# A change to a kernel

A Trainium2 kernel in raw Bass. Each change is traced through the code before it is run; then its result is given, and at the end why.

## The inputs

From the reference program:

~~~python
D_MODEL = 1024
BATCH = 1
SEQ = 512
DEPTH = 1
D_MIX = D_MODEL
D_ATTN = D_MIX // 2
D_CONV = D_MIX - D_ATTN
N_HEADS = 8
HEAD_DIM = D_ATTN // N_HEADS
CONV_WIDTH = 3
MOBA_BLOCK = 256
MOBA_TOPK = 3
Q_CHUNK = 64
ROPE_THETA = 10000.0
EPS = 1e-6
NEG = -1e30
kernel_name = "hymba_moba_shortconv_adaln_block"
_drawn_inputs = setup_inputs
def setup_inputs(seed: int = 0) -> dict:
    key = jax.random.key(seed)
    ks = jax.random.split(key, 13)
    d_in_cols = 4 * D_ATTN + 4 * D_CONV
    x = jax.random.normal(ks[0], (BATCH, SEQ, D_MODEL), jnp.float32)
    c = jax.random.normal(ks[1], (BATCH, D_MODEL), jnp.float32)
    offsets = jax.random.randint(ks[2], (BATCH, 1), 0, 1024, dtype=jnp.int32)
    positions = jnp.arange(SEQ, dtype=jnp.int32)[None, :] + offsets
    w_ada = jax.random.normal(ks[3], (D_MODEL, 3 * D_MODEL), jnp.float32) * (0.5 * D_MODEL ** -0.5)
    b_ada = 0.01 * jax.random.normal(ks[4], (3 * D_MODEL,), jnp.float32)
    g_norm = 1.0 + 0.02 * jax.random.normal(ks[5], (D_MODEL,), jnp.float32)
    w_in = jax.random.normal(ks[6], (D_MODEL, d_in_cols), jnp.float32) * D_MODEL ** -0.5
    w_conv = jax.random.normal(ks[7], (CONV_WIDTH, D_CONV), jnp.float32) * CONV_WIDTH ** -0.5
    g_attn_out = 1.0 + 0.02 * jax.random.normal(ks[8], (D_ATTN,), jnp.float32)
    g_conv_out = 1.0 + 0.02 * jax.random.normal(ks[9], (D_CONV,), jnp.float32)
    w_out = jax.random.normal(ks[10], (D_MIX, D_MODEL), jnp.float32) * D_MIX ** -0.5
    g_final = 1.0 + 0.02 * jax.random.normal(ks[11], (D_MODEL,), jnp.float32)
    return {"x": x, "c": c, "positions": positions, "w_ada": w_ada, "b_ada": b_ada,
            "g_norm": g_norm, "w_in": w_in, "w_conv": w_conv, "g_attn_out": g_attn_out,
            "g_conv_out": g_conv_out, "w_out": w_out, "g_final": g_final}
def setup_inputs(seed=0):
    import zlib
    import numpy as np
    out = dict(_drawn_inputs(seed))
    spreads = {}
    factors = {'b_ada': 6.272, 'g_norm': 7.543, 'g_attn_out': 8.0, 'g_conv_out': 8.0, 'g_final': 2.824}
    for name, (base, spread) in spreads.items():
        noise = np.random.default_rng([zlib.crc32(name.encode()), seed]).standard_normal(out[name].shape)
        drawn = base * np.exp(spread * noise) if base else spread * noise
        out[name] = __import__('jax').numpy.asarray(drawn.astype(out[name].dtype))
    for name, factor in factors.items():
        out[name] = (out[name] * factor).astype(out[name].dtype)
    return out
~~~

## The kernel

This version passes the check below. Parts that the changes do not touch are left out, as marked.

~~~python
import concourse.bass as bass
from concourse import mybir
from contextlib import ExitStack
F32 = mybir.dt.float32
F32R = mybir.dt.float32r
I32 = mybir.dt.int32
ALU = mybir.AluOpType
ACT = mybir.ActivationFunctionType
P = 128
BANK = 512
HD = 64
TAPS = 3
EPS = 1e-6
MASKED = 1e30
PI = 3.141592653589793
TWO_PI_INV = 1.0 / (2.0 * PI)
# ... lines 17 to 23 stand in the diff
W_CONV0, W_ATTN0, NSLOT = NU, NU + 4, NU + 8
HEAD_W = 896
def two_pi_pieces(bits, low):
    pieces, rest, unit = [], 2.0 * PI, 2.0 ** (3 - bits)
    while unit >= low:
        piece = int(rest / unit) * unit
# ... lines 30 to 32 left out
        unit /= 2.0 ** bits
    return pieces
def build(nc, x, c, pos, prm_d, ada_d, whead_d, wslots_d, gfin_d, out):
    S, D = x.shape
    KT, TT, NP = D // P, S // P, 4
    assert S == BANK and KT == 8 and TT == 4 and D == 2 * BANK
# ... lines 39 to 47 left out
    with ExitStack() as ctx:
# ... lines 49 to 60 left out
        def sem(name):
            return ctx.enter_context(nc.semaphore(name))
# ... lines 63 to 68 left out
        w_hi = [at(f"w_hi{i}", base + 8192 * i, [D], F32R) for i in range(6)]
# ... lines 70 to 76 left out
        x2 = at("x2", base, [TT, D])
        ang, turns = at("ang", base + 4096, [TT, 32]), at("turns", base + 4096 + 512, [TT, 32])
        posf = at("posf", base + 4096 + 1024, [TT])
        sin_k, cos_k = at("sin_k", base + 8192, [TT, P]), at("cos_k", base + 10240, [TT, P])
# ... lines 81 to 86 left out
        diag = at("diag", base, [TT, P])
# ... lines 88 to 90 left out
        xt = at("xt", base, [TT, D])
# ... lines 92 to 108 left out
        ident, ones = sb("ident", [P]), sb("ones", [P])
        base = cursor[0]
        gate = sb("gate", [D])
        mod_junk = at("mod_junk", base, [D])
# ... lines 113 to 115 left out
        c_bc = at("c_bc", base, [D])
# ... lines 117 to 121 left out
        ssx, ssx_e, rstd = sb("ssx", [TT]), sb("ssx_e", [TT]), sb("rstd", [TT])
        nhalf = sb("nhalf", [8])
        rmin, psums, prec = sb("rmin", [8]), sb("psums", [8]), sb("prec", [8])
        ssy, rsy = sb("ssy", [2, TT]), sb("rsy", [2, TT])
        ss2, fin_e, fin = sb("ss2", [16]), sb("fin_e", [TT]), sb("fin", [TT])
        assert cursor[0] <= nc.sbuf_usable_end, (cursor[0], nc.sbuf_usable_end)
        ps = ctx.enter_context(nc.psum_tensor("ps", [P, 8 * BANK], F32))
        def bank(b, lo=0, hi=BANK, p0=0, p1=P):
            return ps[p0:p1, b * BANK + lo:b * BANK + hi]
        c_in, pos_in, prm_in, gfin_in = sem("c_in"), sem("pos_in"), sem("prm_in"), sem("gfin_in")
        x_in = [sem(f"x_in{m}") for m in range(TT)]
        a0_in = [sem(f"a0_in{i}") for i in range(2)]
        ada_in = [sem(f"ada_in{i}") for i in range(4)]
        raw_in = [sem(f"raw_in{i}") for i in range(3)]
        x2_in, out_done = [sem(f"x2_in{m}") for m in range(TT)], sem("out_done")
# ... lines 137 to 147 stand in the diff
                                                   sem("qk_lo"))
        scores, row_min, exps, rec_ok, p_norm = sem("scores"), sem("row_min"), sem("exps"), sem("rec_ok"), sem("p_norm")
        p_tr, p_hi, p_lo, pv_out = sem("p_tr"), sem("p_hi"), sem("p_lo"), sem("pv_out")
        y_tmp, y_attn, za_ok, ya_gated = sem("y_tmp"), sem("y_attn"), sem("za_ok"), sem("ya_gated")
        c_copy, u_ok, tap_ok, y_conv = sem("c_copy"), sem("u_ok"), sem("tap_ok"), sem("y_conv")
        zc_ok, yc_gated = sem("zc_ok"), sem("yc_gated")
        READ_BY = {"C": c_copy, "H": u_ok, "B": y_conv, "ZC": zc_ok, "ZA": za_ok}
        sq_ok = [sem("sqc_ok"), sem("sqa_ok")]
        sq_add = [sem("sqc_add"), sem("sqa_add")]
        ssq_out, ssq_ok, rs_ok, diag_ok, bc_out = (sem("ssq_out"), sem("ssq_ok"), sem("rs_ok"), sem("diag_ok"),
                                                   sem("bc_out"))
        y_norm, y_hi, y_lo = sem("y_norm"), sem("y_hi"), sem("y_lo")
        gcol_ok, gdiag_ok, gate_bc, gate_ok = sem("gcol_ok"), sem("gdiag_ok"), sem("gate_bc"), sem("gate_ok")
        acc_out, om_ok, x2_ok, x2_sq, x2_g = sem("acc_out"), sem("om_ok"), sem("x2_ok"), sem("x2_sq"), sem("x2_g")
        fin_sum, fin_rs, fin_left, fin_right = sem("fin_sum"), sem("fin_rs"), sem("fin_left"), sem("fin_right")
        def raw_place(r):
            return raw[r % 3], raw_in[r % 3], 16 * (r // 3 + 1)
        def slot_place(n):
            if n >= W_ATTN0:
                return wa_hi[:, n - W_ATTN0, :], wa_lo[:, n - W_ATTN0, :]
# ... lines 168 to 181 left out
        angle_steps = 1 + 2 + len(pieces) + 3
        block = ctx.enter_context(nc.Block())
        @block.sync
        def _(sp):
            def load_raw(r, src, wide):
                dst, arrived, _ = raw_place(r)
                if 3 <= r < KT + 3:
                    sp.wait_ge(hw_lo, r - 2)
                elif r >= KT + 3:
                    sp.wait_ge(s_lo, r - KT - 2)
                sp.dma_start(dst[:, 0:wide], src).then_inc(arrived, 16)
            def load_ada(j):
                dst, arrived, _ = ada_place(j)
                if j >= 4:
                    sp.wait_ge(mod_step, 2 * ((j - 4 if j < 10 else j - 2) + 1))
                sp.dma_start(dst[:, :, :], ada_d[j]).then_inc(arrived, 16)
            sp.dma_start(crow[0:1, :], c).then_inc(c_in, 16)
            sp.dma_start(posi[:, :], pos).then_inc(pos_in, 16)
            sp.dma_start(prm[:, :], prm_d).then_inc(prm_in, 16)
            for m in range(TT):
                sp.dma_start(xt[:, m, :], x[m * P:(m + 1) * P, :]).then_inc(x_in[m], 16)
                if m % 2:
                    sp.dma_start(ada[0][:, m // 2, :], ada_d[0, :, m // 2, :]).then_inc(a0_in[m // 2], 16)
            for j in range(KT):
                load_raw(j, whead_d[j], HEAD_W)
# ... lines 207 to 223 stand in the diff
                sp.dma_start(out[m * P:(m + 1) * P, :], x2[:, m, :]).then_inc(out_done, 16)
            sp.wait_ge(out_done, 16 * TT)
        @block.scalar
# ... lines 227 to 239 stand in the diff
                    act.wait_ge(x_sq, m)
                nc.scalar.activation(x_junk[:, :], xt[:, m, :], ACT.Square, scale=D ** -0.5,
                                     accum_out=ssx[:, m:m + 1]).then_inc(x_sq, 1)
            def head_w(j):
                src, arrived, count = raw_place(j)
                act.wait_ge(arrived, count)
                if j >= 4:
                    act.wait_ge(chunk_done, j - 3)
                nc.scalar.activation(w_hi[j % 4][:, 0:HEAD_W], src[:, 0:HEAD_W], ACT.Copy).then_inc(hw_hi, 1)
            def slot(n):
                src, arrived, count = raw_place(KT + n)
                act.wait_ge(arrived, count)
                if 2 <= n < 5:
                    act.wait_ge(chunk_done, n + 3)
                elif n == 5:
                    act.wait_ge(head_out, 7)
                elif n >= W_ATTN0:
                    act.wait_ge(unit_out, NU)
# ... lines 258 to 270 stand in the diff
                    act.wait_ge(hlo_ok, j - 1)
                nc.scalar.activation(h32[:, j % 2], bank(0), ACT.Identity, scale=gs[:, j:j + 1],
                                     bias=sh[:, j:j + 1]).then_inc(h_ok, 1)
                act.wait_ge(h_ok, j + 1)
                nc.scalar.activation(h_hi[:, j], h32[:, j % 2], ACT.Copy).then_inc(hhi_ok, 1)
                if j >= KT - 2:
                    slot(j - (KT - 2))
            def q_high(p):
                act.wait_ge(rope_r, 2 * p + 1)
                act.wait_ge(scores, 6 * p)
                for h in range(2):
                    nc.scalar.activation(q_hi[:, h], rq[:, :], ACT.Copy, scale=prm[:, C_QM + h:C_QM + h + 1]
                                         ).then_inc(q_split, 1)
            def k_high(p):
                act.wait_ge(rope_r, 2 * p + 2)
                act.wait_ge(scores, 6 * p)
                nc.scalar.activation(k_hi[:, :], rk[:, :], ACT.Copy).then_inc(k_split, 1)
            def value_high(m):
                act.wait_ge(head_out, 3 + m)
                nc.scalar.activation(v2[:, m, :, 0:HD], bank(V_BANK[m]).rearrange("p (h d) -> p h d", d=HD),
                                     ACT.Copy).then_inc(v_hi, 1)
            def copy_c(p):
                if p == 0:
                    act.wait_ge(head_out, 7)
# ... lines 295 to 297 left out
                nc.scalar.activation(cz[:, :], bank(7 if p == 0 else U[f"C{p}"] % 2), ACT.Copy).then_inc(c_copy, 1)
# ... lines 299 to 311 left out
            def probs_high(p, h):
                act.wait_ge(p_tr, 2 * p + h + 1)
                act.wait_ge(pv_out, 2 * p + h)
                nc.scalar.activation(pt_hi[:, :], ps[:, TB:TB + TRI], ACT.Copy).then_inc(p_hi, 1)
            def other_half(p, h):
                act.wait_ge(pv_out, 2 * p + h + 1)
                act.wait_ge(y_attn, 2 * p)
                src = bank(2, p0=64, p1=128) if h == 0 else bank(3, p0=0, p1=64)
                nc.scalar.activation(ytmp[64 * h:64 * h + 64, :], src, ACT.Copy).then_inc(y_tmp, 1)
            def square_y(g, p):
                if g == 0:
                    act.wait_ge(y_conv, p + 1)
                    src = yc[:, :]
                else:
                    act.wait_ge(y_attn, 2 * p + 2)
                    src = ya_raw[:, p]
                if p >= 2:
                    act.wait_ge(sq_add[g], p - 1)
                nc.scalar.activation(sqsum[:, g] if p == 0 else sq[:, g], src, ACT.Square).then_inc(sq_ok[g], 1)
            def y_high(g):
# ... lines 332 to 337 stand in the diff
            q_high(0)
            k_high(0)
            value_high(2)
            value_high(3)
            copy_c(0)
            slot(3)
            slot(4)
            slot(5)
# ... lines 346 to 357 stand in the diff
            probs_high(0, 1)
            slot(9)
            copy_c(1)
            other_half(0, 1)
            square_y(1, 0)
# ... lines 363 to 368 left out
            silu("ZC1")
            slot(13)
            probs_high(1, 0)
            q_high(2)
# ... lines 373 to 375 left out
            k_high(2)
# ... lines 377 to 385 left out
            for i in range(2):
                act.wait_ge(gate_bc, i + 1)
                nc.scalar.activation(gate[:, i * BANK:(i + 1) * BANK], bank(5 + i), ACT.Copy).then_inc(gate_ok, 1)
            square_y(0, 2)
            slot(18)
            q_high(3)
# ... lines 392 to 395 left out
            k_high(3)
# ... lines 397 to 402 left out
            exponents(3, 0)
            slot(22)
            exponents(3, 1)
            slot(23)
            square_y(0, 3)
# ... lines 408 to 426 stand in the diff
                act.wait_ge(x2_ok, e + 1)
                if e:
                    act.wait_ge(x2_sq, e)
                nc.scalar.activation(sq_junk[:, 0:hi - lo], x2[:, m, lo:hi], ACT.Square, scale=D ** -0.5,
                                     accum_out=ss2[:, e:e + 1]).then_inc(x2_sq, 1)
            def scale_left(m):
                act.wait_ge(fin_rs, m + 1)
                act.wait_ge(x2_g, m + 1)
                nc.scalar.activation(x2[:, m, 0:BANK], x2[:, m, 0:BANK], ACT.Copy,
                                     scale=fin[:, m:m + 1]).then_inc(fin_left, 1)
# ... lines 437 to 442 left out
        def _(pool):
            nc.gpsimd.memset(ident[:, :], 0.0).then_inc(pool_step, 1)
# ... lines 445 to 458 left out
            def slot(n):
                src = raw_place(KT + n)[0]
                hi, lo = slot_place(n)
                pool.wait_ge(s_hi, n + 1)
                nc.gpsimd.tensor_tensor(lo, src[:, :], hi.bitcast(F32), ALU.subtract).then_inc(s_lo, 1)
# ... lines 464 to 468 left out
            def y_rstd(g):
                pool.wait_ge(ssq_ok, g + 1)
                nc.gpsimd.tensor_tensor(rsy[:, g, :], ssy[:, g, :], nhalf[:, 0:TT], ALU.pow).then_inc(rs_ok, 1)
            def y_low(g):
                for p in range(NP):
                    pool.wait_ge(y_hi, NP * g + p + 1)
# ... lines 475 to 490 left out
            slot(20)
            add_square(1, 2)
            for n in range(21, 25):
                slot(n)
            y_rstd(0)
# ... lines 496 to 503 stand in the diff
                slot(n)
            y_low(1)
            for m in range(TT):
                pool.wait_ge(x2_sq, 2 * m + 1)
                if m == 0:
                    pool.wait_ge(gfin_in, 16)
                nc.gpsimd.tensor_tensor(x2[:, m, 0:BANK], x2[:, m, 0:BANK], gfin[:, 0:BANK], ALU.mult).then_inc(x2_g, 1)
# ... lines 511 to 514 left out
        def _(dve):
# ... lines 516 to 518 left out
            def step(ins):
                ins.then_inc(angle, 1)
                steps[0] += 1
                dve.wait_ge(angle, steps[0])
            dve.wait_ge(pos_in, 16)
            dve.wait_ge(prm_in, 16)
            nc.vector.tensor_scalar(b1[:, :], prm[:, C_B + KT:C_B + 2 * KT], 1.0, None, ALU.add).then_inc(b1_ok, 1)
            nc.vector.tensor_copy(posf[:, :], posi[:, :]).then_inc(b1_ok, 1)
            dve.wait_ge(b1_ok, 2)
            for m in range(TT):
                ins = nc.vector.tensor_scalar(ang[:, m, :], prm[:, C_INVF:C_INVF + 32], posf[:, m:m + 1], None, ALU.mult)
            step(ins)
            step(nc.vector.tensor_scalar(turns[:, :, :], ang[:, :, :], TWO_PI_INV, ROUND, ALU.mult, ALU.add))
            step(nc.vector.tensor_scalar(turns[:, :, :], turns[:, :, :], ROUND, None, ALU.subtract))
            for piece in pieces:
                step(nc.vector.scalar_tensor_tensor(out=ang[:, :, :], in0=turns[:, :, :], scalar=-piece,
                                                    in1=ang[:, :, :], op0=ALU.mult, op1=ALU.add))
            step(nc.vector.tensor_scalar(ang[:, :, :], ang[:, :, :], PI_BELOW, -PI_BELOW, ALU.min, ALU.max))
            step(nc.vector.scalar_tensor_tensor(out=turns[:, :, :], in0=ang[:, :, :], scalar=-1.0,
                                                in1=ang[:, :, :], op0=ALU.mult, op1=ALU.min))
            nc.vector.tensor_scalar(turns[:, :, :], turns[:, :, :], PI / 2, None, ALU.add).then_inc(angle, 1)
            def mod_half(j, two):
                if j == 0:
                    src = ada[0]
                    dve.wait_ge(a0_in[two], 16)
# ... lines 544 to 554 stand in the diff
                if two == 0:
                    nc.vector.tensor_scalar(gs[:, j:j + 1], acc[:, j, 0:1], b1[:, j:j + 1],
                                            prm[:, C_GN + j:C_GN + j + 1], ALU.add, ALU.mult).then_inc(mod_ok, 1)
                else:
                    nc.vector.tensor_scalar(sh[:, j:j + 1], acc[:, j, 1:2], prm[:, C_B + j:C_B + j + 1], None,
                                            ALU.add).then_inc(mod_ok, 1)
            def scale_x(m):
# ... lines 562 to 581 stand in the diff
                nc.vector.tensor_tensor(h_lo[:, j], h32[:, j % 2], h_hi[:, j].bitcast(F32), ALU.subtract
                                        ).then_inc(hlo_ok, 1)
            def rope(name):
                p, k = int(name[1]), name[0] == "K"
                count = 2 * p + k
                if p == 0:
                    b = 1 + k
                    dve.wait_ge(head_out, 1 + k)
                    dve.wait_ge(trig_ok, 2)
                else:
                    b = U[name] % 2
                    dve.wait_ge(unit_out, U[name] + 1)
                if k:
                    dve.wait_ge(rope_r, count)
                    dve.wait_ge(k_split, p)
                else:
                    dve.wait_ge(q_split, 2 * p)
                to = rk if k else rq
                nc.vector.tensor_tensor(m1[:, :], bank(b), cos_t[:, :], ALU.mult)
                nc.vector.tensor_tensor(m2[0:64, :], bank(b, p0=64, p1=128), sin_t[64:128, :], ALU.mult)
                nc.vector.tensor_tensor(m2[64:128, :], bank(b, p0=0, p1=64), sin_t[0:64, :], ALU.mult).then_inc(rope_m, 1)
                dve.wait_ge(rope_m, count + 1)
                nc.vector.tensor_tensor(to[:, :], m1[:, :], m2[:, :], ALU.add).then_inc(rope_r, 1)
            def q_low(p):
                dve.wait_ge(q_split, 2 * p + 2)
                dve.wait_ge(rope_r, 2 * p + 1)
                for h in range(2):
                    nc.vector.scalar_tensor_tensor(out=q_lo[:, h], in0=rq[:, :], scalar=prm[:, C_QM + h:C_QM + h + 1],
                                                   in1=q_hi[:, h].bitcast(F32), op0=ALU.mult, op1=ALU.subtract
                                                   ).then_inc(qk_lo, 1)
            def k_low(p):
                dve.wait_ge(k_split, p + 1)
                dve.wait_ge(rope_r, 2 * p + 2)
                nc.vector.tensor_tensor(k_lo[:, :], rk[:, :], k_hi[:, :].bitcast(F32), ALU.subtract).then_inc(qk_lo, 1)
# ... lines 616 to 619 left out
            def conv_taps(p):
# ... lines 621 to 628 left out
                for i in range(TAPS):
                    wc = prm[:, C_WC + NP * i + p:C_WC + NP * i + p + 1]
                    if i == 0:
                        ins = nc.vector.tensor_scalar(yc[:, :], u[:, 0:S], wc, None, ALU.mult)
                    else:
                        dve.wait_ge(tap_ok, 3 * p + i)
                        ins = nc.vector.scalar_tensor_tensor(out=yc[:, :], in0=u[:, i:i + S], scalar=wc, in1=yc[:, :],
# ... lines 636 to 646 left out
            def least(p, h):
# ... lines 648 to 651 left out
                for n, i in enumerate(S_ORDER):
# ... lines 653 to 656 left out
                    dve.tensor_tensor_reduce(probs[h][:, a:a + w], mask[:, S - w:S], ps[:, SB + a:SB + a + w], 1.0,
                                             3.0e38, ALU.add, ALU.min, rmin[:, e:e + 1]).then_inc(row_min, 1)
            def normalise(p, h):
                dve.wait_ge(exps, 8 * p + 4 * h + 4)
                nc.vector.reciprocal(prec[:, 4 * h:4 * h + 4], psums[:, 4 * h:4 * h + 4]).then_inc(rec_ok, 1)
                dve.wait_ge(rec_ok, 2 * p + h + 1)
                for n, i in enumerate(S_ORDER):
                    a, w = S_AT[i], P * (i + 1)
                    e = 4 * h + n
                    ins = nc.vector.tensor_scalar(probs[h][:, a:a + w], probs[h][:, a:a + w], prec[:, e:e + 1], None,
                                                  ALU.mult)
                ins.then_inc(p_norm, 1)
            def probs_low(p, h):
                dve.wait_ge(p_hi, 2 * p + h + 1)
                nc.vector.tensor_tensor(pt_lo[:, :], ps[:, TB:TB + TRI], pt_hi[:, :].bitcast(F32), ALU.subtract
                                        ).then_inc(p_lo, 1)
            def join_halves(p, h):
                dve.wait_ge(y_tmp, 2 * p + h + 1)
                a, b = 64 * h, 64 * h + 64
                nc.vector.tensor_tensor(ya_raw[a:b, p], ytmp[a:b, :], bank(2 + h, p0=a, p1=b), ALU.add).then_inc(y_attn, 1)
            def attn_gated(p):
                dve.wait_ge(za_ok, p + 1)
                dve.wait_ge(sq_ok[1], p + 1)
                dve.wait_ge(y_attn, 2 * p + 2)
                nc.vector.scalar_tensor_tensor(out=ya_raw[:, p], in0=ya_raw[:, p], scalar=prm[:, C_GA + p:C_GA + p + 1],
                                               in1=za[:, :], op0=ALU.mult, op1=ALU.mult).then_inc(ya_gated, 1)
            def y_sums(g):
                dve.wait_ge(ssq_out, g + 1)
# ... lines 685 to 695 stand in the diff
                y = group(g)[0][:, p]
                nc.vector.tensor_tensor(y, y, bank((4, 3)[g]), ALU.mult).then_inc(y_norm, 1)
            rope("Q0")
            rope("K0")
            value_low(0)
            value_low(1)
            q_low(0)
            k_low(0)
            value_low(2)
            value_low(3)
            conv_taps(0)
# ... lines 707 to 720 stand in the diff
            mod_half(8, 1)
            join_halves(0, 1)
            mod_half(9, 0)
            attn_gated(0)
            conv_taps(1)
            least(1, 0)
            mod_half(9, 1)
            conv_out(1)
            normalise(1, 0)
            least(1, 1)
            normalise(1, 1)
            conv_gated(1)
            mod_half(10, 0)
            rope("Q2")
            probs_low(1, 0)
            q_low(2)
            rope("K2")
            join_halves(1, 0)
            probs_low(1, 1)
# ... lines 740 to 746 left out
            nc.vector.tensor_tensor(gcol[:, :], acc[:, KT:, :].rearrange("p a b -> p (a b)"),
                                    prm[:, C_B + 2 * KT:C_B + 3 * KT], ALU.add).then_inc(gcol_ok, 1)
            dve.wait_ge(gcol_ok, 1)
            for i in range(KT):
                ins = nc.vector.tensor_scalar(gdiag[:, i, :], ident[:, :], gcol[:, i:i + 1], None, ALU.mult)
            ins.then_inc(gdiag_ok, 1)
            least(2, 0)
            conv_taps(2)
            normalise(2, 0)
            least(2, 1)
            conv_out(2)
            normalise(2, 1)
            rope("Q3")
            q_low(3)
            probs_low(2, 0)
            rope("K3")
            join_halves(2, 0)
            probs_low(2, 1)
            k_low(3)
# ... lines 766 to 768 left out
            conv_taps(3)
            normalise(3, 0)
            least(3, 1)
            conv_out(3)
            normalise(3, 1)
# ... lines 774 to 780 stand in the diff
            for p in range(NP):
                y_scaled(0, p)
# ... lines 783 to 789 stand in the diff
                m, lo, hi, b = PIECES[e]
                dve.wait_ge(acc_out, e + 1)
                if e == 0:
                    dve.wait_ge(gate_ok, 2)
                if e < 2 * TT and e % 2 == 0:
                    dve.wait_ge(x2_in[m], 16)
# ... lines 796 to 798 left out
                nc.vector.tensor_tensor(o, bank(b, 0, hi - lo), gate[:, lo:hi], ALU.mult).then_inc(om_ok, 1)
                dve.wait_ge(om_ok, e + 1)
                nc.vector.tensor_tensor(x2[:, m, lo:hi], x2[:, m, lo:hi], o, ALU.add).then_inc(x2_ok, 1)
            def sum_out(m):
                e = 2 * m
                dve.wait_ge(x2_sq, e + 2)
                src = ss2[:, e + 1:e + 2]
                if m == TT - 1:
                    nc.vector.tensor_scalar(ss2[:, 12:13], ss2[:, e:e + 1], ss2[:, e + 1:e + 2], None, ALU.add
# ... lines 808 to 810 left out
                    nc.vector.tensor_scalar(fin_e[:, m:m + 1], ss2[:, e + 2:e + 3], ss2[:, 12:13], EPS,
                                            ALU.add, ALU.add).then_inc(fin_sum, 1)
                else:
                    nc.vector.tensor_scalar(fin_e[:, m:m + 1], ss2[:, e:e + 1], ss2[:, e + 1:e + 2], EPS,
                                            ALU.add, ALU.add).then_inc(fin_sum, 1)
# ... lines 816 to 830 left out
        def _(pe):
# ... lines 832 to 837 left out
            for i in range(2):
                nc.tensor.matmul(bank(4 + i), ones[0:1, :], crow[0:1, i * BANK:(i + 1) * BANK], start=True, stop=True
                                 ).then_inc(cb_out, 1)
            pe.wait_ge(ident_ok, 1)
            pe.wait_ge(trig_k, 2)
            for b, src in ((2, sin_k), (3, cos_k)):
                for m in range(TT):
                    ins = nc.tensor.transpose(bank(b, m * P, (m + 1) * P), src[:, m, :], ident[:, :])
            ins.then_inc(trig_tr, 1)
            def x_tile(j):
                if j:
# ... lines 849 to 855 stand in the diff
                i = j % 4
                for b, col in ((1, 0), (2, P)):
                    cols = slice(col, col + P)
                    yield bank(b), w_hi[i][:, cols], w_lo[i][:, cols], h_hi[:, j], h_lo[:, j], True
                for m in range(TT):
                    t = slice(m * P, (m + 1) * P)
                    yield (bank(V_BANK[m]), h_hi[:, j, t], h_lo[:, j, t], w_hi[i][:, 2 * P:2 * P + BANK],
                           w_lo[i][:, 2 * P:2 * P + BANK], False)
# ... lines 864 to 870 stand in the diff
                    pe.wait_ge(cb_ok, 2)
                for o, a_hi, _, b_hi, _, _ in head_operands(j):
                    nc.tensor.matmul(o, a_hi, b_hi, start=(j == 0), stop=False)
                pe.wait_ge(hw_lo, j + 1)
                if j == KT - 1:
                    pe.wait_ge(hlo_ok, j + 1)
                    for o, a_hi, a_lo, b_hi, b_lo, _ in head_operands(j):
                        nc.tensor.matmul(o, a_hi, b_lo, start=False, stop=False)
                        ins = nc.tensor.matmul(o, a_lo, b_hi, start=False, stop=True)
                        ins.then_inc(head_out, 1)
# ... lines 881 to 887 left out
                for o, a_hi, a_lo, b_hi, b_lo, channel_rows in head_operands(j):
                    if channel_rows:
                        ins = nc.tensor.matmul(o, a_hi, b_lo, start=False, stop=False)
                    else:
                        ins = nc.tensor.matmul(o, a_lo, b_hi, start=False, stop=False)
                ins.then_inc(chunk_done, 1)
# ... lines 894 to 898 left out
            def unit(name):
                n = U[name]
                hi, lo = slot_place(n)
                pe.wait_ge(s_lo, n + 1)
                if n == 0:
                    pe.wait_ge(h_ok, KT)
                elif n == 1:
                    pe.wait_ge(rope_m, 1)
                else:
                    pe.wait_ge(*emptied(n - 2))
                for k in range(KT):
                    cols = slice(k * P, (k + 1) * P)
                    ins = mm3(bank(n % 2), hi[:, cols], lo[:, cols], h_hi[:, k], h_lo[:, k], k == 0, k == KT - 1)
                ins.then_inc(unit_out, 1)
            def score(p, h):
                pe.wait_ge(qk_lo, 3 * p + 3)
                if h:
                    pe.wait_ge(row_min, 8 * p + 4)
                elif p:
                    pe.wait_ge(y_attn, 2 * p)
                else:
                    pe.wait_ge(rope_m, 2)
                    pe.wait_ge(v_lo, 2)
                for n, i in enumerate(S_ORDER):
                    w = P * (i + 1)
                    o = ps[:, SB + S_AT[i]:SB + S_AT[i] + w]
                    t = slice(i * P, (i + 1) * P)
                    nc.tensor.matmul(o, q_hi[:, h, t], k_lo[:, 0:w], start=True, stop=False)
                    nc.tensor.matmul(o, q_lo[:, h, t], k_hi[:, 0:w], start=False, stop=False)
                    ins = nc.tensor.matmul(o, q_hi[:, h, t], k_hi[:, 0:w], start=False, stop=True)
                    if n:
                        ins.then_inc(scores, 1)
            def transpose_probs(p, h):
# ... lines 932 to 939 left out
                for i in range(TT):
                    for j in range(i + 1):
                        a = S_AT[i] + j * P
                        o = TB + T_AT[j] + (i - j) * P
                        ins = nc.tensor.transpose(ps[:, o:o + P], probs[h][:, a:a + P], ident[:, :])
                ins.then_inc(p_tr, 1)
            def values(p, h):
                pe.wait_ge(p_lo, 2 * p + h + 1)
                pe.wait_ge(row_min, 8 * p + 8)
                for j in range(TT):
                    for n, pt in enumerate((pt_lo, pt_hi)):
                        ins = nc.tensor.matmul(bank(2 + h, j * P, BANK), v2[:, j, 2 * p + h, :],
# ... lines 952 to 954 left out
            def gate_rows():
                pe.wait_ge(gdiag_ok, 1)
                pe.wait_ge(p_lo, 4)
                for i in range(2):
                    for j in range(4):
                        ins = nc.tensor.matmul(bank(5 + i, j * P, (j + 1) * P), ones[:, :], gdiag[:, 4 * i + j, :],
                                               start=True, stop=True)
                    ins.then_inc(gate_bc, 1)
            def y_squares(g):
                b = (4, 3)[g]
                pe.wait_ge(sq_ok[g], NP)
                pe.wait_ge(sq_add[g], NP - 2)
                if g == 0:
                    pe.wait_ge(row_min, 8 * NP)
                else:
                    pe.wait_ge(y_attn, 2 * NP)
                for m in range(TT):
                    t = slice(m * P, (m + 1) * P)
                    nc.tensor.matmul(bank(b, m, m + 1), sqsum[:, g, t], ones[:, 0:1], start=True, stop=False)
                    ins = nc.tensor.matmul(bank(b, m, m + 1), sq[:, g, t], ones[:, 0:1], start=False, stop=True)
                ins.then_inc(ssq_out, 1)
            def y_rows(g):
                b = (4, 3)[g]
                pe.wait_ge(diag_ok, g + 1)
                for m in range(TT):
                    ins = nc.tensor.matmul(bank(b, m * P, (m + 1) * P), ones[:, :], diag[:, m, :], start=True, stop=True)
                ins.then_inc(bc_out, 1)
            def project(g, e, pairs=range(4)):
# ... lines 983 to 985 left out
                for p in pairs:
                    n = (W_ATTN0 if g else W_CONV0) + p
                    pe.wait_ge(s_lo, n + 1)
                    pe.wait_ge(y_lo, NP * g + p + 1)
                    w_h, w_l = slot_place(n)
                    ins = mm3(bank(b, 0, hi - lo), y_h[:, p, t], y_l[:, p, t], w_h[:, lo:hi], w_l[:, lo:hi],
                              g == 0 and p == 0, g == 1 and p == NP - 1)
                return ins
# ... lines 994 to 1003 stand in the diff
            transpose_probs(0, 1)
            unit("C1")
            values(0, 1)
            unit("H1")
            score(1, 0)
            unit("B1")
            score(1, 1)
            unit("ZC1")
            unit("Q2")
            transpose_probs(1, 0)
            unit("K2")
            values(1, 0)
            transpose_probs(1, 1)
            unit("ZA1")
            values(1, 1)
            unit("C2")
            score(2, 0)
            unit("H2")
            score(2, 1)
            gate_rows()
            unit("B2")
            unit("Q3")
            transpose_probs(2, 0)
            unit("K3")
            values(2, 0)
            transpose_probs(2, 1)
            unit("ZC2")
            values(2, 1)
            unit("C3")
            score(3, 0)
            unit("H3")
            score(3, 1)
            unit("B3")
            unit("ZC3")
            y_squares(0)
            transpose_probs(3, 0)
            unit("ZA2")
            y_rows(0)
            values(3, 0)
            transpose_probs(3, 1)
# ... lines 1044 to 1055 stand in the diff
            project(0, 5)
            pe.wait_ge(y_attn, 2 * NP - 1)
            project(0, 6)
            for p in range(NP):
                for e in range(2):
                    ins = project(1, e, [p])
                    if p == NP - 1:
                        ins.then_inc(acc_out, 1)
            pe.wait_ge(y_norm, 2 * NP)
# ... lines 1065 to 1073 left out
def host_layout(v):
    import numpy as np
    D, A = 1024, 512
# ... lines 1077 to 1088 left out
        for two in range(2):
# ... lines 1090 to 1125 left out
~~~

## The check

Each version is built for the chip and then run in the instruction-level simulator with its race detector on. The run must end, and the outputs must be finite and agree with the reference within bounds. A version can fail by a data race, a semaphore race, a deadlock, NaN or inf, wrong values, a read of memory that it has not written, or a refusal by the build. The simulator fills memory that was never written with NaN and refuses most reads of bytes that still belong to an earlier tile.

## Change 1, to the kernel above

~~~diff
--- before.py
+++ after.py
@@ -17,7 +17,7 @@
 ROUND = 1.5 * 2.0 ** 23
 PI_BELOW = 3.1415925
 C_B, C_GN, C_GA, C_GC, C_WC, C_SIGN, C_QM, C_INVF, N_PRM = 0, 24, 32, 36, 40, 52, 53, 64, 96
-UNITS = ["H0", "B0", "ZC0", "Q1", "K1", "ZA0", "C1", "H1", "B1", "ZC1", "Q2", "K2", "ZA1",
+UNITS = ["H0", "B0", "Q1", "K1", "ZC0", "ZA0", "C1", "H1", "B1", "ZC1", "Q2", "K2", "ZA1",
          "C2", "H2", "B2", "Q3", "K3", "ZC2", "C3", "H3", "B3", "ZC3", "ZA2", "ZA3"]
 U = {name: n for n, name in enumerate(UNITS)}
 NU = len(UNITS)
@@ -137,11 +137,11 @@
         pool_step, ident_ok, mask_ok, ones_ok, u0_ok = (sem("pool_step"), sem("ident_ok"), sem("mask_ok"),
                                                         sem("ones_ok"), sem("u0_ok"))
         c_silu, cb_out, cb_ok = sem("c_silu"), sem("cb_out"), sem("cb_ok")
-        x_sq, x_rstd, x_norm, x_tr = sem("x_sq"), sem("x_rstd"), sem("x_norm"), sem("x_tr")
+        x_sq, x_rstd, x_norm, x_norm3, x_tr = sem("x_sq"), sem("x_rstd"), sem("x_norm"), sem("x_norm3"), sem("x_tr")
         angle, trig_k, trig_tr, trig_ok = sem("angle"), sem("trig_k"), sem("trig_tr"), sem("trig_ok")
         mod_step, mod_ok, b1_ok = sem("mod_step"), sem("mod_ok"), sem("b1_ok")
         h_ok, hhi_ok, hlo_ok = sem("h_ok"), sem("hhi_ok"), sem("hlo_ok")
-        hw_hi, hw_lo, chunk_done, head_out = sem("hw_hi"), sem("hw_lo"), sem("chunk_done"), sem("head_out")
+        hw_hi0, hw_hi, hw_lo, chunk_done, head_out = sem("hw_hi0"), sem("hw_hi"), sem("hw_lo"), sem("chunk_done"), sem("head_out")
         s_hi, s_lo, unit_out = sem("s_hi"), sem("s_lo"), sem("unit_out")
         v_hi, v_lo = sem("v_hi"), sem("v_lo")
         rope_m, rope_r, q_split, k_split, qk_lo = (sem("rope_m"), sem("rope_r"), sem("q_split"), sem("k_split"),
@@ -207,17 +207,15 @@
                 if j + 1 < KT:
                     load_ada(j + 1)
             for n in range(NSLOT):
-                if n == W_CONV0 + 4:
-                    sp.wait_ge(scores, 3 * 2 * NP)
-                    sp.wait_ge(qk_lo, 3 * NP)
-                    for m in range(TT):
-                        sp.dma_start(x2[:, m, :], x[m * P:(m + 1) * P, :]).then_inc(x2_in[m], 16)
                 load_raw(KT + n, wslots_d[n], D)
                 if n in (2, 3, 14, 15):
                     load_ada({2: 8, 3: 9, 14: 10, 15: 11}[n])
                 if n == NU - 1:
                     sp.wait_ge(mod_step, 2 * NADA)
                     sp.dma_start(gfin[:, :], gfin_d.partition_broadcast(P)).then_inc(gfin_in, 16)
+            sp.wait_ge(scores, 3 * 2 * NP)
+            for m in range(TT):
+                sp.dma_start(x2[:, m, :], x[m * P:(m + 1) * P, :]).then_inc(x2_in[m], 16)
             for m in range(TT):
                 sp.wait_ge(fin_left, m + 1)
                 sp.wait_ge(fin_right, m + 1)
@@ -227,13 +225,6 @@
         def _(act):
             act.wait_ge(c_in, 16)
             nc.scalar.activation(crow[0:1, :], crow[0:1, :], ACT.Silu).then_inc(c_silu, 1)
-            act.wait_ge(angle, angle_steps)
-            for src, dst in ((ang, sin_k), (turns, cos_k)):
-                nc.scalar.activation(dst[:, :, :].rearrange("p m (r f) -> p m r f", r=4),
-                                     src[:, :, :].unsqueeze(2).broadcast_to([P, TT, 4, 32]), ACT.Sin).then_inc(trig_k, 1)
-            for i in range(2):
-                act.wait_ge(cb_out, i + 1)
-                nc.scalar.activation(c_bc[:, i * BANK:(i + 1) * BANK], bank(4 + i), ACT.Copy).then_inc(cb_ok, 1)
             def square_x(m):
                 act.wait_ge(x_in[m], 16)
                 if m:
@@ -258,13 +249,22 @@
                 elif n >= 6:
                     act.wait_ge(unit_out, n - 5)
                 nc.scalar.activation(slot_place(n)[0], src[:, :], ACT.Copy).then_inc(s_hi, 1)
-            for m in range(TT):
-                square_x(m)
+            square_x(0)
+            square_x(1)
+            act.wait_ge(angle, angle_steps)
+            for src, dst in ((ang, sin_k), (turns, cos_k)):
+                nc.scalar.activation(dst[:, :, :].rearrange("p m (r f) -> p m r f", r=4),
+                                     src[:, :, :].unsqueeze(2).broadcast_to([P, TT, 4, 32]), ACT.Sin).then_inc(trig_k, 1)
+            square_x(2)
+            square_x(3)
             act.wait_ge(trig_tr, 1)
             nc.scalar.activation(sin_t[:, :], bank(2), ACT.Copy, scale=prm[:, C_SIGN:C_SIGN + 1]).then_inc(trig_ok, 1)
             nc.scalar.activation(cos_t[:, :], bank(3), ACT.Copy).then_inc(trig_ok, 1)
+            act.wait_ge(x_rstd, TT)
+            nc.scalar.activation(xt[:, TT - 1, :], xt[:, TT - 1, :], ACT.Copy, scale=rstd[:, TT - 1:TT]).then_inc(x_norm3, 1)
             for j in range(KT):
-                head_w(j)
+                if j:
+                    head_w(j)
                 act.wait_ge(mod_ok, 2 * j + 2)
                 act.wait_ge(x_tr, j + 1)
                 if j >= 2:
@@ -332,6 +332,11 @@
                 for p in range(NP):
                     act.wait_ge(y_norm, NP * g + p + 1)
                     nc.scalar.activation(group(g)[1][:, p], group(g)[0][:, p], ACT.Copy).then_inc(y_hi, 1)
+            def y_diag(g):
+                act.wait_ge(rs_ok, g + 1)
+                for m in range(TT):
+                    ins = nc.scalar.activation(diag[:, m, :], ident[:, :], ACT.Copy, scale=rsy[:, g, m:m + 1])
+                ins.then_inc(diag_ok, 1)
             slot(2)
             value_high(0)
             value_high(1)
@@ -346,12 +351,12 @@
             exponents(0, 0)
             slot(6)
             square_y(0, 0)
+            q_high(1)
             exponents(0, 1)
+            slot(7)
+            k_high(1)
             silu("ZC0")
-            slot(7)
-            q_high(1)
             probs_high(0, 0)
-            k_high(1)
             slot(8)
             silu("ZA0")
             other_half(0, 0)
@@ -408,19 +413,23 @@
             slot(24)
             silu("ZC3")
             probs_high(3, 0)
+            y_diag(0)
             slot(25)
             slot(26)
             silu("ZA2")
             slot(27)
+            slot(28)
             other_half(3, 0)
             probs_high(3, 1)
             y_high(0)
             silu("ZA3")
-            slot(28)
             other_half(3, 1)
             square_y(1, 3)
-            for n in range(W_ATTN0, NSLOT):
-                slot(n)
+            slot(W_ATTN0)
+            slot(W_ATTN0 + 1)
+            y_diag(1)
+            slot(W_ATTN0 + 2)
+            slot(W_ATTN0 + 3)
             y_high(1)
             def square_out(e):
                 m, lo, hi, _ = PIECES[e]
@@ -496,8 +505,8 @@
             slot(25)
             slot(26)
             slot(27)
+            slot(28)
             y_low(0)
-            slot(28)
             slot(29)
             y_rstd(1)
             for n in range(30, NSLOT):
@@ -544,11 +553,14 @@
                 else:
                     src, arrived, count = ada_place(j)
                     dve.wait_ge(arrived, count)
-                if j == 0 and two == 0:
+                if j == 0:
+                    dve.wait_ge(cb_out, 2)
+                if j == 1 and two == 0:
                     dve.wait_ge(cb_ok, 2)
                 if j or two:
                     dve.wait_ge(mod_step, 2 * j + two)
-                dve.tensor_tensor_reduce(mod_junk[:, :], src[:, two, :], c_bc[:, :], 1.0, 0.0, ALU.mult, ALU.add,
+                c_rows = c_bc[:, :] if j else ps[:, 4 * BANK:6 * BANK]
+                dve.tensor_tensor_reduce(mod_junk[:, :], src[:, two, :], c_rows, 1.0, 0.0, ALU.mult, ALU.add,
                                          acc[:, j, two:two + 1]).then_inc(mod_step, 1)
             def mod_column(j, two):
                 dve.wait_ge(mod_step, 2 * j + two + 1)
@@ -562,20 +574,24 @@
                 dve.wait_ge(x_rstd, m + 1)
                 nc.vector.tensor_scalar(xt[:, m, :], xt[:, m, :], rstd[:, m:m + 1], None, ALU.mult).then_inc(x_norm, 1)
             scale_x(0)
+            mod_half(0, 0)
             scale_x(1)
-            mod_half(0, 0)
             mod_column(0, 0)
             scale_x(2)
-            scale_x(3)
             mod_half(0, 1)
             mod_column(0, 1)
+            src, arrived, count = raw_place(0)
+            dve.wait_ge(arrived, count)
+            nc.vector.tensor_copy(w_hi[0][:, 0:HEAD_W], src[:, 0:HEAD_W]).then_inc(hw_hi0, 1)
+            for i in range(2):
+                nc.vector.tensor_copy(c_bc[:, i * BANK:(i + 1) * BANK], bank(4 + i)).then_inc(cb_ok, 1)
             for j in range(KT):
                 if j:
                     for two in range(2):
                         mod_half(j, two)
                     for two in range(2):
                         mod_column(j, two)
-                dve.wait_ge(hw_hi, j + 1)
+                dve.wait_ge(hw_hi if j else hw_hi0, j if j else 1)
                 nc.vector.tensor_tensor(w_lo[j % 4][:, 0:HEAD_W], raw_place(j)[0][:, 0:HEAD_W],
                                         w_hi[j % 4][:, 0:HEAD_W].bitcast(F32), ALU.subtract).then_inc(hw_lo, 1)
                 dve.wait_ge(hhi_ok, j + 1)
@@ -685,11 +701,6 @@
                 b = (4, 3)[g]
                 nc.vector.tensor_scalar(ssy[:, g, :], bank(b, 0, TT), 1.0 / (NP * P), EPS, ALU.mult, ALU.add
                                         ).then_inc(ssq_ok, 1)
-            def y_diag(g):
-                dve.wait_ge(rs_ok, g + 1)
-                for m in range(TT):
-                    ins = nc.vector.tensor_scalar(diag[:, m, :], ident[:, :], rsy[:, g, m:m + 1], None, ALU.mult)
-                ins.then_inc(diag_ok, 1)
             def y_scaled(g, p):
                 dve.wait_ge(bc_out, g + 1)
                 dve.wait_ge((yc_gated, ya_gated)[g], p + 1)
@@ -707,14 +718,14 @@
             least(0, 0)
             conv_out(0)
             normalise(0, 0)
+            rope("Q1")
             least(0, 1)
+            rope("K1")
+            normalise(0, 1)
+            q_low(1)
+            k_low(1)
+            probs_low(0, 0)
             conv_gated(0)
-            normalise(0, 1)
-            rope("Q1")
-            rope("K1")
-            q_low(1)
-            probs_low(0, 0)
-            k_low(1)
             mod_half(8, 0)
             join_halves(0, 0)
             probs_low(0, 1)
@@ -774,7 +785,6 @@
             y_sums(0)
             probs_low(3, 0)
             conv_gated(3)
-            y_diag(0)
             attn_gated(2)
             join_halves(3, 0)
             probs_low(3, 1)
@@ -783,7 +793,6 @@
             join_halves(3, 1)
             y_sums(1)
             attn_gated(3)
-            y_diag(1)
             for p in range(NP):
                 y_scaled(1, p)
             def residual(e):
@@ -849,7 +858,10 @@
                     pe.wait_ge(h_ok, j)
                 for m in range(TT):
                     if j == 0:
-                        pe.wait_ge(x_norm, m + 1)
+                        if m < TT - 1:
+                            pe.wait_ge(x_norm, m + 1)
+                        else:
+                            pe.wait_ge(x_norm3, 1)
                     ins = nc.tensor.transpose(bank(0, m * P, (m + 1) * P), xt[:, m, j * P:(j + 1) * P], ident[:, :])
                 ins.then_inc(x_tr, 1)
             def head_operands(j):
@@ -864,7 +876,7 @@
                 cols = slice(HEAD_W - P, HEAD_W)
                 yield bank(7), w_hi[i][:, cols], w_lo[i][:, cols], h_hi[:, j], h_lo[:, j], True
             def head_chunk(j):
-                pe.wait_ge(hw_hi, j + 1)
+                pe.wait_ge(hw_hi if j else hw_hi0, j if j else 1)
                 pe.wait_ge(hhi_ok, j + 1)
                 if j == 0:
                     pe.wait_ge(trig_ok, 2)
@@ -994,10 +1006,10 @@
             unit("H0")
             unit("B0")
             score(0, 0)
+            unit("Q1")
+            score(0, 1)
+            unit("K1")
             unit("ZC0")
-            score(0, 1)
-            unit("Q1")
-            unit("K1")
             transpose_probs(0, 0)
             unit("ZA0")
             values(0, 0)
@@ -1044,12 +1056,12 @@
             unit("ZA3")
             values(3, 1)
             project(0, 0)
+            y_squares(1)
             project(0, 1)
-            y_squares(1)
             project(0, 2)
+            y_rows(1)
             pe.wait_ge(y_norm, NP)
             project(0, 3)
-            y_rows(1)
             pe.wait_ge(za_ok, 3)
             project(0, 4)
             pe.wait_ge(za_ok, 4)
~~~

### Trace

1. Hunks, in order.
 - UNITS: Q1 and K1 move ahead of ZC0; this touches unit banks 0 and 1 and the slot order.
 - New semaphores `x_norm3` and `hw_hi0`.
 - SP: the x2 loads move behind all slot loads, and the `qk_lo` wait goes.
 - ACT: the c_bc copies go; Sin moves after two squares; `xt[:, 3]` is scaled here; `head_w(0)` goes.
 - ACT: `y_diag` arrives; q_high(1), k_high(1), slot(7), slot(28) and silu ZC0 move.
 - Pool: slot(28) goes before y_low(0).
 - DVE: mod_half(0, ·) reads PSUM banks 4-5; DVE copies w_hi[0] and c_bc; the order of p=0/1 work changes; `y_diag` goes.
 - PE: waits on `x_norm3` and `hw_hi0`; unit order; y_squares(1) and y_rows(1) move up.

2. UNITS. The indices become H0 0, B0 1, Q1 2, K1 3, ZC0 4, ZA0 5, with later ones unchanged. PE issues H0, B0, Q1, K1, ZC0, ZA0, the same order, so `unit_out` reaches U+1 at each unit. Q1 writes bank 0, K1 bank 1, ZC0 bank 0. `rope` uses `U[name] % 2` and `unit_out, U[name] + 1`: Q1 reads bank 0 at 3, K1 bank 1 at 4. `emptied` and the host's packing of the slots are left out; in the printed code `unit` and `rope` index by name.

3. Does the new p=0/1 order deadlock? PE Q1 needs s_lo 3 and H0 emptied, which conv_taps(0) supplies earlier on DVE. score(0,1) needs row_min 4 from least(0,0). PE K1 needs B0 emptied by conv_out(0), ahead of normalise(0,0).
 DVE's normalise(0,0) needs exps 4, from exponents(0,0), ahead of q_high(1) on ACT. rope Q1 then needs unit_out 3 and q_split 2. ACT's q_high(1) needs rope_r 3 and scores 6; score(0,1) does not need ACT past that point. DVE's least(0,1), then rope K1 (unit_out 4, rope_r 3, k_split 1), then normalise(0,1) on exps 8, which ACT issues after q_high(1). k_high(1) needs rope_r 4. ZC0 needs Q1 read, rope_m 3. No cycle.

4. Are q and k buffers overwritten early? q_high(1) and k_high(1) wait `scores, 6 * p` = 6, all three increments of both score calls. q_low(1) waits q_split 4 and k_low(1) k_split 2, both behind that wait. rq is rewritten after q_split 2 and behind rope's own wait for rope_m 3, which DVE raises in an instruction after q_low(0). Ordered.

5. The x2 load loses `qk_lo, 3 * NP`. `score(p, h)` has `pe.wait_ge(qk_lo, 3 * p + 3)`, 12 at p=3, and each call gives 3 scores, 24 in all. So scores 24 implies qk_lo 12. The last slot load, r = 40, waits s_lo 30, slots 0 to 29, none of which needs x2. The residuals that need x2_in come after all of it.

6. mod_half(0, two) reads `ps[:, 4 * BANK:6 * BANK]`, 1024 columns, against `src[:, two, :]` of 1024. It waits cb_out 2. Only one input is in PSUM, the number the Trainium skill's PSUM page allows a VectorE instruction, and the advanced-details page states that one instruction may read several banks. Who writes those banks next? head_chunk(0), behind `cb_ok, 2`, raised by DVE copies placed after both reductions; mod_column(0, 1) has waited mod_step 2 by then. mod_half(1, 0) waits cb_ok 2 before reading c_bc. PE meanwhile writes banks 2, 3 and 0.

7. w_hi[0] is copied by DVE after its raw arrival, raising hw_hi0 once. head_w runs for j = 1..7, so hw_hi is 1 after j=1 and 7 after j=7; both readers wait `hw_hi` at j, or `hw_hi0` at 1. w_lo[0] waits hw_hi0 too, so the same-engine read after write is covered. raw[0] is refilled at r=3 behind hw_lo 1, raised after both reads. Output dtype F32R on DVE already occurs for w_lo. Another hw_hi reader could sit only in a left-out line.

8. xt[3]: ACT waits x_rstd 4, scales in place after its own square_x(3), raises x_norm3. PE waits x_norm 1, 2, 3 and then x_norm3; DVE raises x_norm three times. Startup order: DVE's angle chain precedes scale_x, so ACT's `angle` wait after square_x(1) is met; square_x(2) then follows, which scale_x(2) needs through x_rstd 3. PE's trig_k 2 is met, then trig_tr. ACT's x_rstd 4 depends only on its own squares and Pool. No cycle.

9. y_diag(0) on ACT waits rs_ok 1. That comes from Pool y_rstd(0), after slots 21-24 (ACT slot(24) is earlier), and from y_sums(0), after PE y_squares(0), whose square_y(0, 3) is earlier on ACT. ACT reads ident, ordered through PE's ident_ok and trig_tr. PE y_rows(0) follows ZA2, whose slot 23 is done. The diag overlay's former owner is in left-out lines; every DVE operation up to y_sums(0) is ordered by ssq_ok, and what stood between it and the old y_diag was probs_low(3, 0) and conv_gated(3), plus nothing printed that owns diag.

10. Does y_diag(1) overwrite diag while y_rows(0) reads it? rs_ok 2 follows ssq_ok 2, ssq_out 2, and PE y_squares(1), issued after y_rows(0). The Trainium skill's TensorE page says matmuls complete in program order, so the reads are over.

11. Tail cycle check. ACT slot(28) waits unit_out 23, ZC3, and raw r=36 needs s_lo 26, before Pool y_low(0). project(0, 0) needs s_lo 29 and y_lo 4; both come. y_squares(1) needs y_attn 8, from join_halves(3, 1), fed by other_half(3, 1), after y_high(0) and silu ZA3; ZA3 and values(3, 1) are ahead of project on PE. ACT slots 29 and 30 need s_lo 27 and 28. Pool y_rstd(1) follows slot(29), which ACT has issued. y_rows(1) then gets diag_ok 2. Bank 3 is free since y_attn 8, and y_rows(1) overwrites y_sums' columns only after ssq_ok 2 through rs_ok.

12. Weighing: no cycle, missing wait or miscount appears in the printed lines. The riskiest new access is diag written from ACT while PE may read it; `act.wait_ge(rs_ok, g + 1)` with PE order closes it for g = 1. What remains is the overlay of diag and other hidden lines. The forecast is a pass.

Verdict before the run: it passes the check (chance of passing: 80 in 100).

### Result

The version passed the check. It also gave the right result on a Trainium2 chip.

## Why change 1 passed

A near version failed with a semaphore race:

~~~text
SemaphoreRace: Activation (I-300) increments semaphore 145:hw_hi from 1 to 2 and is not ordered after DVE (I-927)'s wait for it >= 1, which can be met by DVE (I-923) (incremented it to 1) and also by this update: on hardware the wait may pass after either.
~~~

From that version to this one:

~~~diff
--- before.py
+++ after.py
@@ -142,5 +142,5 @@
         mod_step, mod_ok, b1_ok = sem("mod_step"), sem("mod_ok"), sem("b1_ok")
         h_ok, hhi_ok, hlo_ok = sem("h_ok"), sem("hhi_ok"), sem("hlo_ok")
-        hw_hi, hw_lo, chunk_done, head_out = sem("hw_hi"), sem("hw_lo"), sem("chunk_done"), sem("head_out")
+        hw_hi0, hw_hi, hw_lo, chunk_done, head_out = sem("hw_hi0"), sem("hw_hi"), sem("hw_lo"), sem("chunk_done"), sem("head_out")
         s_hi, s_lo, unit_out = sem("s_hi"), sem("s_lo"), sem("unit_out")
         v_hi, v_lo = sem("v_hi"), sem("v_lo")
@@ -583,5 +583,5 @@
             src, arrived, count = raw_place(0)
             dve.wait_ge(arrived, count)
-            nc.vector.tensor_copy(w_hi[0][:, 0:HEAD_W], src[:, 0:HEAD_W]).then_inc(hw_hi, 1)
+            nc.vector.tensor_copy(w_hi[0][:, 0:HEAD_W], src[:, 0:HEAD_W]).then_inc(hw_hi0, 1)
             for i in range(2):
                 nc.vector.tensor_copy(c_bc[:, i * BANK:(i + 1) * BANK], bank(4 + i)).then_inc(cb_ok, 1)
@@ -592,5 +592,5 @@
                     for two in range(2):
                         mod_column(j, two)
-                dve.wait_ge(hw_hi, j + 1)
+                dve.wait_ge(hw_hi if j else hw_hi0, j if j else 1)
                 nc.vector.tensor_tensor(w_lo[j % 4][:, 0:HEAD_W], raw_place(j)[0][:, 0:HEAD_W],
                                         w_hi[j % 4][:, 0:HEAD_W].bitcast(F32), ALU.subtract).then_inc(hw_lo, 1)
@@ -877,5 +877,5 @@
                 yield bank(7), w_hi[i][:, cols], w_lo[i][:, cols], h_hi[:, j], h_lo[:, j], True
             def head_chunk(j):
-                pe.wait_ge(hw_hi, j + 1)
+                pe.wait_ge(hw_hi if j else hw_hi0, j if j else 1)
                 pe.wait_ge(hhi_ok, j + 1)
                 if j == 0:
@@ -1060,7 +1060,7 @@
             project(0, 1)
             project(0, 2)
+            y_rows(1)
             pe.wait_ge(y_norm, NP)
             project(0, 3)
-            y_rows(1)
             pe.wait_ge(za_ok, 3)
             project(0, 4)
~~~

The easiest place to break was the hand-over of chunk 0. DVE now makes `w_hi[0]` while ACT still makes chunks 1 to 7 in `head_w(j)`. In the near version both raised `hw_hi`, and the readers waited `hw_hi, j + 1`.

ACT's `head_w(1)` waits only for its raw load. Ahead of it on ACT, `mod_ok, 2` comes from `mod_column(0, 1)`, which DVE issues before its copy of `w_hi[0]`. So no printed line orders ACT's increment behind that copy. The message says this: ACT's increment of `hw_hi` from 1 to 2 is not ordered after DVE's wait for 1, which DVE (I-923) or this update can meet. I-923 is likely the `tensor_copy` into `w_hi[0]`, I-927 the wait before the subtract, and I-300 `head_w(1)`.

This version gives DVE its own `hw_hi0`. `hw_hi if j else hw_hi0, j if j else 1` leaves each wait with one engine's increments: `hw_hi0` reaches 1 once, and `hw_hi` is raised by ACT in order from 1 to 7. The rule behind the message: an increment that a wait does not count must be ordered after that wait or after the increments that it counts. `x_norm3` is separate from DVE's `x_norm` in the same way. The y_rows(1) move also differs between the versions but does not touch `hw_hi`.

The trace in hindsight. Step 7 decided it: it counts `hw_hi0` once and `hw_hi` 1 to 7, but does not ask whether two engines raise one semaphore with no order between them, the race the near version had; step 12 ranked `diag` as riskier. Step 8 does list `x_norm` as raised three times with `x_norm3` apart. Steps 2, 3, 8 and 9 rested partly on left-out lines: `emptied`, the host packing, the Pool work that raises `x_rstd`, and the former owner of the bytes under `diag`. No step checked the banks in `PIECES` against the moved y_squares(1) and y_rows(1). The pass settles these for the simulator run, and the chip run gave the right result.

To carry over. When one iteration of a producer loop moves to another engine, check, for each wait on its semaphore, that every increment it does not count is ordered after the wait or after the increments it counts; here a separate semaphore for the moved iteration, used by every printed reader, did that.
